# A change to a kernel

A Trainium2 kernel in Tile. Each change is traced through the code before it is run; then its result is given, and at the end why.

## The inputs

From the reference program:

~~~python
D_MODEL = 1024
BATCH = 1
SEQ = 1024
DEPTH = 1
CHUNK = 64
HEAD_DIM = 64
M_HEADS = 4
R_HEADS = 6
W_HEADS = 6
M_WIDTH = M_HEADS * HEAD_DIM
R_WIDTH = R_HEADS * HEAD_DIM
W_WIDTH = W_HEADS * HEAD_DIM
MIX_WIDTH = M_WIDTH + R_WIDTH + W_WIDTH
CONV_WIDTH = 4
W_LORA = 64
A_LORA = 64
G_LORA = 128
D_FF = -(-8 * D_MODEL // (3 * 256)) * 256
M_COLS = 4 * M_WIDTH + 2 * M_HEADS
R_COLS = 4 * R_WIDTH
W_COLS = 3 * W_WIDTH + W_LORA + A_LORA + G_LORA
P_COLS = M_COLS + R_COLS + W_COLS
RMS_EPS = 1e-6
HEAD_LN_EPS = 1e-5
RWKV_LN_EPS = 64e-5
ROPE_BASE = 10000.0
M_INIT = -1e30
kernel_name = "hybrid_mlstm_retention_rwkv7_trunk"
_first_inputs = setup_inputs
_narrow_inputs = setup_inputs
~~~

The reference program's inputs, by name, type and shape:

~~~text
x: float32 [1, 1024, 1024]
w_in: float32 [1, 1024, 3976]
ln1_g: float32 [1, 1024]
ln2_g: float32 [1, 1024]
lnf_g: float32 [1024]
m_conv: float32 [1, 4, 512]
m_b_i: float32 [1, 4]
m_b_f: float32 [1, 4]
m_ln_g: float32 [1, 256]
rw_mu: float32 [1, 1408]
rw_w0: float32 [1, 384]
rw_w_up: float32 [1, 64, 384]
rw_a0: float32 [1, 384]
rw_a_up: float32 [1, 64, 384]
rw_g_up: float32 [1, 128, 384]
rw_k_k: float32 [1, 384]
rw_k_a: float32 [1, 384]
rw_r_k: float32 [1, 384]
rw_ln_g: float32 [1, 384]
rw_ln_b: float32 [1, 384]
w_out: float32 [1, 1024, 1024]
w_gate: float32 [1, 1024, 2816]
w_up: float32 [1, 1024, 2816]
w_down: float32 [1, 2816, 1024]
~~~

## The kernel

This version passes the check below. Parts that the changes do not touch are left out, as marked.

~~~python
import math
from contextlib import ExitStack, nullcontext
from itertools import chain
import numpy as np
import concourse.bass as bass
import concourse.tile as tile
from concourse import mybir
from concourse._compat import with_exitstack
F32 = mybir.dt.float32
F32R = mybir.dt.float32r
AF = mybir.ActivationFunctionType
ALU = mybir.AluOpType
# ... lines 13 to 15 left out
P = 128
T = 1024
D = 1024
HF = 512
KT = 8
DH = 64
NC64 = 16
D_FF = 2816
FT = D_FF // P
# ... lines 25 to 38 left out
for _name, _w in (
    ("ident", 128), ("bones", 128), ("ind", 2), ("mask_k", 64), ("mask_r", 64), ("reset", 128), ("causal", 128), ("center", 128),
# ... lines 41 to 46 left out
def trunk_kernel(ctx: ExitStack, tc: tile.TileContext, a: dict, out: bass.AP):
    nc = tc.nc
    V, S, G, PE, SY = nc.vector, nc.scalar, nc.gpsimd, nc.tensor, nc.sync
    const = ctx.enter_context(tc.tile_pool(name="const", bufs=1))
# ... lines 51 to 53 left out
    wp = ctx.enter_context(tc.tile_pool(name="wp", bufs=1))
    ev = ctx.enter_context(tc.tile_pool(name="ev", bufs=4))
    ps_a = ctx.enter_context(tc.tile_pool(name="ps_a", bufs=3, space=PSUM))
# ... lines 57 to 59 left out
        return ps_a.tile([P, HF], F32, name="acc", tag="acc")
    def misc_tile():
        return ps_m.tile([P, HF], F32, name="misc", tag="misc")
# ... lines 63 to 69 left out
    def cc(name):
        lo, hi = CST[name]
        return cst[:, lo:hi]
    def split_hi(hi, src, scale=1.0):
        S.activation(hi, src, AF.Copy, scale=scale)
# ... lines 75 to 77 left out
        return wp.tile([P, 528], dtype, name=name, tag=name, bufs=bufs)[:, 0:k * n].rearrange("p (k c) -> p k c", k=k)
    def w_part(src):
        raw = w_tile(*src.shape[1:], "wraw", F32, WRAW)
# ... lines 81 to 83 left out
        hi, lo = (w_tile(*raw.shape[1:], n, F32R, WHL) for n in ("whi", "wlo"))
# ... lines 85 to 90 left out
        return split_parts([w_part(src[:, k:k + 4]) for k in (0, 4)], eng)
    def three(ps, w, xh, xl, ks=range(KT)):
        for k in ks:
            hi, lo = w[k]
            PE.matmul(ps, lhsT=hi, rhs=xh[:, k, :], start=(k == 0), stop=False)
            PE.matmul(ps, lhsT=hi, rhs=xl[:, k, :], start=False, stop=False)
            dense[0] = PE.matmul(ps, lhsT=lo, rhs=xh[:, k, :], start=False, stop=(k == KT - 1)).ins
    clock, events = [10.0], {}
# ... lines 99 to 104 stand in the diff
        live = [[0.0, None, g] for g in gens + sharing]
        holder = None
        while live:
            ready = [math.inf if (holder and s is not holder and s[2] in sharing) else
                     max(s[0], events.get(s[1], math.inf)) if s[1] else s[0] for s in live]
            clock[0] = max(clock[0], min(ready))
            s = next(s for s, r in zip(live, ready) if r <= clock[0])
            with nullcontext() if s[2] in sharing or dense[0] is None else tc.issue_after(dense[0]):
                got = next(s[2], None)
            if s is holder:
                holder = None
            if got is None:
                live.remove(s)
            elif isinstance(got, str):
# ... lines 119 to 126 left out
    def rms_stats(pool, acc, ntt, tag, dst):
        ps = misc_tile()
        for t in range(ntt):
            for j, s in enumerate(acc):
# ... lines 131 to 134 left out
    def rms_expand(ps, rstd, t0, n):
        for t in range(n):
            PE.matmul(ps[:, t * P:(t + 1) * P], lhsT=rstd[:, t0 + t:t0 + t + 1].broadcast_to([P, P]),
                      rhs=ident, start=True, stop=True)
    two = (0, 1)
    ym_dram = [dram.tile([HF, 256], F32, name=f"ym_dram{h}", tag=f"ym_dram{h}") for h in two]
    yw_dram = [dram.tile([2, P, HF], F32, name=f"yw_dram{h}", tag=f"yw_dram{h}") for h in two]
    gate_dram = [dram.tile([6, P, HF], F32, name=f"gate_dram{h}", tag=f"gate_dram{h}") for h in two]
    add_dram = [dram.tile([3, P, HF], F32, name=f"add_dram{h}", tag=f"add_dram{h}") for h in two]
    mqk_dram = [dram.tile([4, P, HF], F32, name=f"mqk_dram{h}", tag=f"mqk_dram{h}") for h in two]
    v_dram = [dram.tile([HF, 2048], F32, name=f"v_dram{h}", tag=f"v_dram{h}") for h in two]
# ... lines 146 to 150 left out
    def rows_of(q):
        return slice(q * 64, (q + 1) * 64)
    big = ctx.enter_context(tc.tile_pool(name="big", bufs=2))
    ph1 = ctx.enter_context(ExitStack())
    sb = ph1.enter_context(tc.tile_pool(name="sb", bufs=1, reuse_waits="tile"))
    at = ph1.enter_context(tc.tile_pool(name="at", bufs=1, reuse_waits="tile"))
    NT = 9
    LAT, CHAIN, INV, ATT, NORM, MIX = (1.2, 1.6), 3.4, 28.0, 4.0, 4.0, 1.6
    def tmp(shape=None, name="t"):
        t = sb.tile([P, 520], F32, name=name, tag="t", bufs=NT)
        if shape is None:
            return t[:, 0:HF]
        n = int(np.prod(shape[1:]))
        v = t[:shape[0], 0:n]
        if len(shape) == 3:
            v = v.rearrange("p (a b) -> p a b", b=shape[2])
        return v
# ... lines 168 to 199 left out
    hw0 = const.tile([P, 3], F32, name="hw0")
# ... lines 201 to 208 left out
        S.activation(hi, xt, AF.Copy, scale=vc("ln1_g", k))
# ... lines 210 to 212 left out
        xt, acc = raw[h][:, k, :], sums[h][k % 2]
# ... lines 214 to 235 left out
        S.copy(out=RS[:, h * HF:(h + 1) * HF], in_=ps)
# ... lines 237 to 252 left out
    def proj(*tiles, ws=None, between=iter(())):
        ws = ws or [load_w(a["w_cm"][idx], V) for idx, _ in tiles]
        for h in range(2):
            for (idx, done), w in zip(tiles, ws):
# ... lines 257 to 263 left out
                yield (PART, 0.0, True) if h == 0 or w is not ws[-1] else (PART, 0.0)
# ... lines 265 to 268 left out
    carries = sb.tile([P, 11], F32, name="carry", tag="carry")
    def shift_mix(idx, alloc_p, alloc_m, done):
        carry = carries[:, idx:idx + 1]
        def mix(h, ps):
# ... lines 273 to 281 left out
            S.activation(m, p[:, 1:HF + 1], AF.Copy, scale=omu[:, idx:idx + 1])
# ... lines 283 to 286 left out
    def take_wa(h, m):
        S.activation(m[0:64, :], m[0:64, :], AF.Tanh)
        wa.append(m)
    rkv = {}
    def rwkv_proj():
        rp = lambda: tmp((P, HF + 1), "rp")
        tiles = [shift_mix(0, rp, lambda: sb.tile([P, HF], F32, name="wa", tag="wa", bufs=2), take_wa)]
        for i in range(3):
            if i:
                yield f"taken{i - 1}"
            for n, j in (("r", 2), ("k", 5), ("v", 8)):
                def take(h, m, n=n, i=i):
                    rkv[n, i, h] = m
                    if n == "v":
                        signal(f"rkv{i}{h}", 1.5)
                tiles.append(shift_mix(j + i, rp, tmp, take))
            if i == 0:
                yield from proj(*tiles[:3], ws=first, between=x_steps())
                tiles = tiles[3:]
            for tile_ in tiles:
                yield from proj(tile_)
# ... lines 308 to 310 left out
    def rwkv_prep():
        for i in range(3):
            for h in range(2):
                yield f"rkv{i}{h}"
                if i:
                    yield f"chain{i - 1}{h}"
                yield from rwkv_half(i, h, *(rkv[n, i, h] for n in "rkv"))
    def rwkv_half(i, h, r, k, v):
        ch = slice(i * P, (i + 1) * P)
        pa = misc_tile()
        PE.matmul(pa, lhsT=up[64:128, ch], rhs=wa[h][64:128, :], start=True, stop=True)
        pw = misc_tile()
# ... lines 323 to 328 stand in the diff
        S.activation(t1, kk, AF.Square)
        pn = misc_tile()
        for t in range(4):
            PE.matmul(pn[:, 2 * t:2 * t + 2], lhsT=t1[:, t * P:(t + 1) * P], rhs=cc("ind"), start=True, stop=True)
        rn = sb.tile([P, 8], F32, name="rn", tag="rn")
        V.tensor_scalar(rn, pn[:, 0:8], 1e-24, None, ALU.max)
        G.tensor_tensor(rn, rn, neghalf[:, 0:8], ALU.pow)
        yield 2.6, 4.0
        S.activation(t1, th, AF.Identity, scale=hka[:, i:i + 1], bias=oka[:, i:i + 1])
        V.tensor_tensor(k, k, t1, ALU.mult)
        V.scalar_tensor_tensor(t1, in0=r, scalar=vc("r_k", i), in1=k, op0=ALU.mult, op1=ALU.mult)
        pb = misc_tile()
        PE.matmul(pb, lhsT=cc("bones"), rhs=t1, start=True, stop=True)
        V.tensor_tensor(t1, pb, v, ALU.mult)
        S.activation(t1, t1, AF.Identity, bias=vc("ln_b", i))
        SY.dma_start(out=add_dram[h][i], in_=t1)
        X = sb.tile([P, 8, 2, 64], F32, name="X", tag="X", bufs=2)
        pt = misc_tile()
        for t in range(4):
            PE.matmul(pt[:, t * P:(t + 1) * P], lhsT=v[:, t * P:(t + 1) * P], rhs=cc("center"), start=True, stop=True)
        p4 = pt.rearrange("p (t q d) -> p t q d", t=4, q=2)
        S.copy(out=X[64:128, 1::2, 0, :], in_=p4[64:128, :, 0, :])
# ... lines 351 to 358 stand in the diff
        er = tmp((P, 8, 65), "er")
        G.memset(er[:, :, 0:1], 1.0)
        S.activation(er[:, :, 1:65], c3(cs), AF.Exp, scale=-EDEC)
        ek = cs
        S.activation(ek, cs, AF.Exp, scale=EDEC)
        if h:
            signal(f"taken{i}", 3.0)
        yield 2.0, 6.0
        pe = misc_tile()
        for t in range(4):
            for q in range(2):
                PE.matmul(pe[rows_of(q), t * P:(t + 1) * P],
                          lhsT=rn[:, 2 * t + q:2 * t + q + 1].broadcast_to([P, 64]), rhs=ident,
# ... lines 372 to 375 left out
        E = big.tile([P, 8, 2, 256], F32, name="E", tag="E")
        kb = sb.tile([P, 8, 2, 64], F32, name="kb", tag="kb")
        for q in range(2):
            rows = rows_of(q)
            V.tensor_tensor(kb[rows, :, q, :], c3(th)[rows], c3(ek)[rows], ALU.mult)
            V.tensor_tensor(kb[rows, :, 1 - q, :], c3(k)[rows], c3(ek)[rows], ALU.mult)
            V.tensor_tensor(E[rows, :, q, 128:192], c3(kk)[rows], er[rows, :, 0:64], ALU.mult)
            G.tensor_tensor(E[rows, :, q, 192:256], c3(r)[rows], er[rows, :, 1:65], ALU.mult)
# ... lines 384 to 394 stand in the diff
                msk = cc("mask_k").unsqueeze(1).broadcast_to([P, 4, 64])
                V.tensor_tensor(E[orow, cs4, q, 192:256], g4[rows, :, 0:64], msk[rows], ALU.mult)
                V.tensor_tensor(E[orow, cs4, q, 128:192], g4[orow, :, 0:64], msk[orow], ALU.mult)
                V.tensor_tensor(E[:, cs4, q, 64:128], g4[:, :, 64:128],
                                cc("mask_r").unsqueeze(1).broadcast_to([P, 4, 64]), ALU.mult)
        dl = sb.tile([P, 8], F32, name="dl", tag="dl", bufs=3)
        G.tensor_copy(dl, er[:, :, 64])
        inv = rwkv_inverse_issue(i, h, E)
        hv_E[i, h] = E, inv
        signal(f"ab{i}{h}", 3.0)
        yield 2.2, 4.0
        V.tensor_tensor(kb, kb, er[:, :, 64:65].unsqueeze(3).broadcast_to([P, 8, 2, 64]), ALU.mult)
        for c0 in range(0, 8, 4):
            pt = misc_tile()
            for c in range(4):
                PE.transpose(out=pt[:, c * P:(c + 1) * P], in_=kb[:, c0 + c, :, :].rearrange("p a t -> p (a t)"),
                             identity=ident)
            S.copy(out=E[:, c0:c0 + 4, :, 0:64], in_=pt.rearrange("p (c q d) -> p c q d", c=4, q=2))
        hv[i, h] = dict(E=E, X=X, dl=dl)
        signal(f"prep{i}{h}", 1.0)
        yield 1.0, 1.0
    blk = lambda q, b: slice((1 - q) * 64 + b * 32, (1 - q) * 64 + b * 32 + 32)
    col = lambda b: slice(192 + b * 32, 224 + b * 32)
    lane = lambda g: slice(32 * g, 32 * g + 32)
    def rwkv_inverse_issue(i, h, E):
        ab_d = dram.tile([2, 2, 8, 32, 32], F32, name="ab_d", tag=f"ab_d{i}{h}")
        for q in range(2):
            for b in range(2):
                SY.dma_start(out=ab_d[b, q].rearrange("c s t -> s c t"), in_=E[blk(q, b), :, q, col(b)])
        return ab_d
    def rwkv_inverse():
        for i in range(3):
            for h in range(2):
                yield f"ab{i}{h}"
                E, ab_d = hv_E[i, h]
                MN = sb.tile([P, 32, 32], F32, name="MN", tag="MN")
                R = sb.tile([P, 8, 32], F32, name="R", tag="R")
                SY.dma_start(out=MN, in_=ab_d.rearrange("b q c s t -> (b q c) (s t)").unsqueeze(0).broadcast_to([4, 32, 1024]))
# ... lines 433 to 436 left out
                with late(V):
                    V.tensor_tensor(tv, mf[:, 34:34 + 15 * 66:66].unsqueeze(2).broadcast_to([P, 15, 32]), MN[:, 2:31:2], ALU.mult)
                V.tensor_tensor(MN[:, 1:30:2], MN[:, 1:30:2], tv, ALU.add)
                for u in range(1, 31, 2):
                    n, w = (u + 4) // 4, 31 - u
                    tv = sb.tile([P, 256], F32, name="rt", tag="tq", bufs=2)[:, 0:2 * n * w].rearrange("p (s j t) -> p s j t", j=2, t=w)
                    V.tensor_tensor(tv, R[:, 0:n, u:u + 2].unsqueeze(3).broadcast_to([P, n, 2, w]),
                                    MN[:, u:u + 2, u + 1:32].unsqueeze(1).broadcast_to([P, n, 2, w]), ALU.mult)
# ... lines 445 to 449 left out
                for g in range(4):
                    G.memset(rf[lane(g), g::36], 1.0)
                SY.dma_start(out=r_d.rearrange("b q c (j g) t -> g (b q c) j t", g=4), in_=R)
                T11, Q = (sb.tile([P, 8, 32], F32, name="tq", tag="tq", bufs=2) for _ in two)
                for q in range(2):
                    for b in range(2):
                        SY.dma_start(out=E[blk(q, b), :, q, col(b)], in_=r_d[b, q].rearrange("c s t -> s c t"))
                yield 0.0, 9.0
# ... lines 458 to 463 stand in the diff
                    for q in range(2):
                        PE.matmul(q3[blk(q, 1), c, :], lhsT=E[blk(q, 0), c, q, col(1)], rhs=T11[blk(q, 0), c, :],
                                  start=True, stop=True)
                for q in range(2):
                    S.copy(out=Q[blk(q, 1)], in_=q3[blk(q, 1)])
                for c in range(8):
                    for q in range(2):
                        PE.matmul(r3[blk(q, 0), c, :], lhsT=Q[blk(q, 1), c, :], rhs=E[blk(q, 1), c, q, col(1)],
                                  start=True, stop=True)
                for q in range(2):
                    S.copy(out=E[blk(q, 0), :, q, col(1)], in_=r3[blk(q, 0)])
                signal(f"inv{i}{h}", 2.5)
                yield 1.7, 3.0
    def rwkv_chain():
        for i in range(3):
            yield from rwkv_chain_pair(i)
    def rwkv_chain_pair(i):
        st = None
        for h in range(2):
            yield f"inv{i}{h}"
            yield f"prep{i}{h}"
            E, X, dl = (hv[i, h][n] for n in ("E", "X", "dl"))
            for c in range(8):
                if c == 7 and h == 0:
                    yield f"prep{i}1"
                if c % 4 == 0:
                    if len(yws) > 1:
                        yield f"out{len(yws) - 2}"
                    yw = sb.tile([P, 4, 64], F32, name="yw", tag="yw", bufs=2)
                    var = sb.tile([P, 4], F32, name="yvar", tag="yvar", bufs=2)
                first, last = h == 0 and c == 0, h == 1 and c == 7
                if first:
                    st = sb.tile([P, 64], F32, name="st", tag="st", bufs=2)
                    G.memset(st, 0.0)
                    for q in range(2):
                        G.memset(X[rows_of(q), 0, q, :], 0.0)
                chn = chain_tile()
                pm = sb.tile([P, 64], F32, name="pm", tag="pm", bufs=2)
                for q in range(2):
                    PE.matmul(chn[rows_of(1 - q), 0:64], lhsT=E[:, c, q, 128:192], rhs=X[:, c, q, :],
                              start=True, stop=True, skip_group_check=True)
                S.copy(out=pm, in_=chn[:, 0:64])
                yield 0.4, LAT[0]
                for q in range(2):
                    PE.matmul(chn[rows_of(q), 64:128], lhsT=E[rows_of(1 - q), c, q, 192:256], rhs=pm[rows_of(1 - q), :],
                              start=False, stop=True, skip_group_check=True)
                for q in range(2):
                    d, o = rows_of(q), rows_of(1 - q)
                    PE.matmul(chn[o, 192:256], lhsT=E[d, c, q, 192:256], rhs=st[d, :], start=False, stop=False,
                              skip_group_check=True)
# ... lines 514 to 516 left out
                for q in range(2):
                    if not last:
                        PE.matmul(chn[rows_of(q), 128:192], lhsT=E[:, c, q, 0:64], rhs=X[:, c, q, :], start=False, stop=True,
                                  skip_group_check=True)
                for q in range(2):
                    PE.matmul(chn[rows_of(1 - q), 192:256], lhsT=E[:, c, q, 64:128], rhs=X[:, c, q, :], start=False, stop=True,
                              skip_group_check=True)
                if not last:
                    nX, n = (X, c + 1) if c < 7 else (hv[i, 1]["X"], 0)
                    nst = sb.tile([P, 64], F32, name="st", tag="st", bufs=2)
# ... lines 527 to 551 left out
                    gate = lambda: sb.tile([P, 256], F32, name="gate", tag="gate", bufs=2)
# ... lines 553 to 578 left out
    def rwkv_gate():
        gup = a_tile("gup")
        SY.dma_start(out=gup, in_=a["g_up"])
        def take(h, s):
            S.activation(s, s, AF.Tanh, scale=0.5)
            V.tensor_scalar(s, s, 0.5, 0.5, ALU.mult, ALU.add)
            for i in range(3):
                pg = misc_tile()
                PE.matmul(pg, lhsT=gup[:, i * P:(i + 1) * P], rhs=s, start=True, stop=True)
                for w in range(2):
                    g = etmp(name="g")
                    S.activation(g, pg, AF.Copy, scale=1.0 if w else vc("ln_g", i))
                    SY.dma_start(out=gate_dram[h][3 * w + i], in_=g)
# ... lines 592 to 616 left out
    def tok_proj(g, ts=range(KT)):
# ... lines 618 to 630 left out
        for t in ts:
# ... lines 632 to 635 left out
                rot = at.tile([P, P], F32, name="rot", tag="rot", bufs=2)
# ... lines 637 to 647 left out
            elif g in (2, 3, 4):
                v4, o4 = (z.rearrange("p (h x d) -> p h x d", x=2, d=32) for z in (vt, o))
                cs = rot.rearrange("p (w x d) -> p w x d", w=2, x=2)
# ... lines 651 to 673 left out
    def a_tile(name, n=384, parts=P):
        return at.tile([P, 384], F32, name=name, tag="a", bufs=11)[0:parts, 0:n]
    def mlstm_gates():
# ... lines 677 to 684 left out
        V.scalar_tensor_tensor(t0, in0=gf, scalar=-1.0, in1=gf, op0=ALU.mult, op1=ALU.min)
        S.activation(t0, t0, AF.Exp)
        S.activation(t0, t0, AF.Ln, bias=1.0)
        V.scalar_tensor_tensor(t0, in0=gf, scalar=0.0, in1=t0, op0=ALU.min, op1=ALU.subtract)
        V.tensor_tensor_scan(gf, data0=ones, data1=t0, initial=0.0, op0=ALU.mult, op1=ALU.add)
        V.tensor_tensor(gg, gi, gf, ALU.subtract)
        V.tensor_tensor_scan(t1, data0=ones, data1=gg, initial=M_INIT, op0=ALU.mult, op1=ALU.max)
# ... lines 692 to 712 left out
        S.activation(gf, gf, AF.Exp, scale=-1.0)
        S.activation(gi, t1, AF.Exp, scale=-1.0, bias=mpl)
        S.activation(t0, gg, AF.Exp, bias=ng)
        V.tensor_scalar(t0, t0, 0.125, None, ALU.mult)
        dec = at.tile([32, 1], F32, name="dec", tag="dec")
        S.activation(dec, mpl, AF.Exp, bias=ng)
        d_d = dram.tile([32], F32, name="d_d", tag="d_d")
        SY.dma_start(out=d_d.unsqueeze(1), in_=dec)
        decr = at.tile([P, 8, 2], F32, name="decr", tag="decr")
        dfull = at.tile([P, 32], F32, name="dfull", tag="dfull")
        SY.dma_start(out=dfull, in_=d_d.unsqueeze(0).broadcast_to([P, 32]))
        dv = dfull.rearrange("r (c p q) -> r q c p", q=2, p=2)
        for q in range(2):
            S.copy(out=decr[rows_of(q)], in_=dv[rows_of(q), q])
        tok = at.tile([P, 4, 8, 4], F32, name="gtok", tag="gtok")
        pt = misc_tile()
        for w, z in enumerate((gg, gf, gi, t0)):
            PE.transpose(out=pt[:, w * 32:(w + 1) * 32], in_=z, identity=ident[0:32, 0:32])
        S.copy(out=tok, in_=pt[:, 0:P].rearrange("p (w c h) -> p w c h", w=4, c=8))
        mg.update(g_d=g_d, decr=decr, gs=tok[:, 0], emr=tok[:, 1], iw=tok[:, 2], sw=tok[:, 3])
    CS, RR = {}, {}
    def head_norm(y, n, eps, sq, gate):
        S.activation(sq, y, AF.Square)
        var = sb.tile([P, 8], F32, name="var", tag="var", bufs=2)[:, 0:n]
# ... lines 737 to 739 left out
    def norm_factor(y, var, n, eps):
        V.tensor_scalar(var, var, 1.0 / 64, eps, ALU.mult, ALU.add)
        G.tensor_tensor(var, var, neghalf[:, 0:n], ALU.pow)
        G.tensor_tensor(y, y, var.unsqueeze(2).broadcast_to([P, n, 64]), ALU.mult)
    def chunk_of(c):
        return c // 4, slice((c % 4) * P, (c % 4) * P + P)
    def mlstm_load(c):
        h2, sl = chunk_of(c)
        qT, kT = (a_tile("mq", 256).rearrange("p (k t) -> p k t", k=2) for _ in two)
        for z, k0 in ((qT, 0), (kT, 2)):
            SY.dma_start(out=z, in_=mqk_dram[h2][k0:k0 + 2, :, sl].rearrange("k p t -> p k t"))
        MV = a_tile("MV", 260).rearrange("p (h d) -> p h d", h=4)
# ... lines 752 to 754 left out
        for q in range(2):
            w = a_tile("w", 256).rearrange("p (h t) -> p h t", h=2)
            SY.dma_start(out=w, in_=mg["g_d"][4 * c + q:4 * c + 4:2, :].unsqueeze(0).broadcast_to([P, 2, P]))
            ws.append(w)
        return qT, kT, MV, ws
    def mlstm_weights(c, ws):
        for q, w in enumerate(ws):
            G.tensor_tensor(w, w, cc("causal").unsqueeze(1).broadcast_to([P, 2, P]), ALU.add)
    def mlstm_exps(c, ws):
        for q, w in enumerate(ws):
            for p in range(2):
                hd = 2 * p + q
                S.activation(w[:, p, :], w[:, p, :], AF.Exp, scale=-1.0, bias=mg["gs"][:, c, hd:hd + 1])
    def mlstm_chunk(c, qT, kT, MV, ws):
        h2, sl = chunk_of(c)
        og = a_tile("og", 256)
        SY.dma_start(out=og, in_=v_dram[h2][sl, 256:512])
        hh = a_tile("hh", 260).rearrange("p (h d) -> p h d", h=4)
        scores = [misc_tile() for _ in two]
        for p in range(2):
            for q, pss in enumerate(scores):
# ... lines 776 to 789 stand in the diff
            if c:
                V.tensor_tensor(dst, p4[:, 1], mg["iw"][:, c, q::2].unsqueeze(2).broadcast_to([P, 2, 65]), ALU.mult)
                V.tensor_tensor(dst, dst, p4[:, 0], ALU.add)
            else:
                V.tensor_copy(dst, p4[:, 0])
        if c < KT - 1:
            pk = misc_tile()
            for p in range(2):
                PE.transpose(out=pk[:, p * P:(p + 1) * P], in_=kT[:, p, :], identity=ident)
            ks = a_tile("mks", 256).rearrange("p (h d) -> p h d", d=64)
            V.tensor_tensor(ks, pk[:, 0:256].rearrange("p (h d) -> p h d", d=64),
                            mg["sw"][:, c, :].unsqueeze(2).broadcast_to([P, 4, 64]), ALU.mult)
            pc = misc_tile()
            p3 = pc[:, 0:130].rearrange("p (a e) -> p a e", a=2)
            for p in range(2):
                for q in range(2):
                    PE.matmul(p3[rows_of(q), p, :], lhsT=ks[:, 2 * p + q, :], rhs=MV[:, 2 * p + q, :], start=True, stop=True)
            nw = at.tile([P, 2, 65], F32, name="CS", tag="CS", bufs=2)
            if c == 0:
                S.copy(out=nw, in_=p3)
            else:
                for p in range(2):
                    V.scalar_tensor_tensor(nw[:, p, :], in0=CS["t"][:, p, :], scalar=mg["decr"][:, c, p:p + 1],
                                           in1=p3[:, p, :], op0=ALU.mult, op1=ALU.add)
            CS["t"] = nw
        return hh, og
    def mlstm_finish(c, hh, og):
# ... lines 817 to 819 left out
        V.scalar_tensor_tensor(dn, in0=hh[:, :, 64], scalar=-1.0, in1=hh[:, :, 64], op0=ALU.mult, op1=ALU.max)
        V.tensor_tensor(dn, dn, mg["emr"][:, c, :], ALU.max)
        V.reciprocal(dn, dn)
        V.tensor_tensor(y, y, dn.unsqueeze(2).broadcast_to([P, 4, 64]), ALU.mult)
        head_norm(y, 4, 1e-5, a_tile("ysq", 256).rearrange("p (h d) -> p h d", d=64), og.rearrange("p (h d) -> p h d", d=64))
        SY.dma_start(out=ym_dram[h2][sl].rearrange("p (h d) -> p h d", d=64), in_=y)
    def ret_load(c):
        h2, sl = chunk_of(c)
        tiles = []
        for w in range(3):
            z = a_tile("rqkv"[0] + "qkv"[w])
            SY.dma_start(out=z, in_=v_dram[h2][sl, 512 + 384 * w:896 + 384 * w])
            tiles.append(z)
        return tiles
    def ret_chunk(c, qt, kt, RV):
        h2, sl = chunk_of(c)
        qkT = []
        for z in (qt, kt):
            pk = misc_tile()
            for p in range(3):
                PE.transpose(out=pk[:, p * P:(p + 1) * P], in_=z[:, p * P:(p + 1) * P], identity=ident)
            zT = a_tile("rT").rearrange("p (k t) -> p k t", k=3)
            S.copy(out=zT, in_=pk[:, 0:384].rearrange("p (k t) -> p k t", k=3))
            qkT.append(zT)
        qT, kT = qkT
        y = a_tile("ry").rearrange("p (h d) -> p h d", d=64)
        scores = [misc_tile() for _ in two]
        for p in range(3):
# ... lines 848 to 867 stand in the diff
            pr = misc_tile()
            p3 = pr[:, 0:192].rearrange("p (a e) -> p a e", a=3)
            for p in range(3):
                for q in range(2):
                    hd = slice((2 * p + q) * 64, (2 * p + q) * 64 + 64)
                    PE.matmul(p3[rows_of(q), p, :], lhsT=kt[:, hd], rhs=RV[:, hd], start=True, stop=True)
            nw = at.tile([P, 3, 64], F32, name="RR", tag="RR", bufs=2)
            if c:
                V.tensor_tensor(nw, p3, RR["t"], ALU.add)
                V.tensor_tensor(nw, nw, cc("cdec").unsqueeze(2).broadcast_to([P, 3, 64]), ALU.mult)
            else:
                V.tensor_tensor(nw, p3, cc("cdec").unsqueeze(2).broadcast_to([P, 3, 64]), ALU.mult)
            RR["t"] = nw
        return (y,)
    def ret_finish(c, y):
        h2, sl = chunk_of(c)
        rg = a_tile("rg").rearrange("p (h d) -> p h d", d=64)
        SY.dma_start(out=rg, in_=v_dram[h2][sl, 1664:2048].rearrange("p (h d) -> p h d", d=64))
        head_norm(y, 6, 1e-5, a_tile("ysq").rearrange("p (h d) -> p h d", d=64), rg)
    def ret_store(c, y):
        h2, sl = chunk_of(c)
        yh, yl = yT[h2]
        pt = misc_tile()
        for p in range(3):
            PE.transpose(out=pt[:, p * P:(p + 1) * P], in_=y[:, 2 * p:2 * p + 2, :].rearrange("p h d -> p (h d)"), identity=ident)
        p3 = pt[:, 0:384].rearrange("p (k t) -> p k t", k=3)
        split_hi(yh[:, 2:5, sl], p3)
        split_lo(yl[:, 2:5, sl], p3, yh[:, 2:5, sl])
    yT, x2, sqa2, h2h, h2l = [], [], [], [], []
    x2_dram = [dram.tile([KT, P, HF], F32, name=f"x2_dram{h}", tag=f"x2_dram{h}") for h in two]
    def norms():
        for h in range(2):
            yield f"mlstm{h}"
            yield f"proj{h}"
            yh, yl = yT[h]
            for t in range(0, 4, 2):
                ym = tmp((P, 2, 256), "ym")
                SY.dma_start(out=ym, in_=ym_dram[h][t * P:(t + 2) * P].rearrange("(t p) c -> p t c", p=P))
                yield 0.0, 4.0
                for k in range(2):
                    pt = misc_tile()[:, 0:256]
                    for j in range(2):
                        PE.transpose(out=pt[:, j * P:(j + 1) * P], in_=ym[:, j, k * P:(k + 1) * P], identity=ident)
                    sl = slice(t * P, (t + 2) * P)
                    S.activation(yh[:, k, sl], pt, AF.Copy, scale=vc("m_ln_g", k))
# ... lines 913 to 915 left out
            for i in range(2):
                yield f"out{4 * i + 2 * h + 1}"
                yw = tmp(name="ywt")
# ... lines 919 to 924 left out
            yield f"ret{h}"
            signal(f"normed{h}", 2.0)
    def out_tile(h, d, w, between=iter(()), after=None):
# ... lines 928 to 936 left out
        def rest():
            if d == 0:
                sqa2.append(etmp(name="sqa2"))
# ... lines 940 to 944 left out
            S.activation(x[:, d, :], r, AF.Copy, scale=vc("ln2_g", d))
        if after is None:
            rest()
        else:
            after.append(rest)
    def load_residual(h):
        x2.append(big.tile([P, KT, HF], F32, name=f"x2_{h}", tag="E"))
        for d in range(KT):
            SY.dma_start(out=x2[h][:, d, :], in_=a["xT"][:, d, h * HF:(h + 1) * HF])
    def out_proj():
        yield "normed0"
        load_residual(0)
        for d in range(KT):
            w = load_w(a["w_out"][d])
            for n, _ in enumerate(out_tile(0, d, w)):
# ... lines 960 to 963 left out
    def second_norm(h, after=1):
        for _ in range(after):
# ... lines 966 to 968 left out
        for _ in range(4):
            yield
        pr = misc_tile()
        rms_expand(pr, rs, 0, 4)
        S.copy(out=RS[:, h * HF:(h + 1) * HF], in_=pr)
    def fillers():
        yield from rwkv_gate()
        yield from tok_proj(0)
        for j in range(4):
            yield from mlstm_proj(j)
        gates = mlstm_gates()
        next(gates)
        for n, got in enumerate(tok_proj(1)):
# ... lines 982 to 985 left out
        for g in range(2, 5):
            yield from tok_proj(g)
        for h in range(2):
            for g in range(5, 8):
                yield from tok_proj(g, range(4 * h, 4 * h + 4))
                if g == 6:
                    signal(f"qkv_r{h}", 5.0)
            yT.append([act.tile([P, KT, HF], F32R, name="act", tag="act") for _ in two])
            signal(f"proj{h}", 5.0)
    def attention():
        def weigh(t, args):
            if len(args) == 4:
                with late(G):
                    mlstm_weights(t, args[-1])
        def exps(t, args):
# ... lines 1001 to 1008 stand in the diff
            yield start
            args, before = load(ts.start), None
            yield 0.0, 6.0
            weigh(ts.start, args)
# ... lines 1013 to 1019 stand in the diff
                if t < ts.stop - 1:
                    weigh(t + 1, args)
                if store and before:
                    yield f"proj{t // 4}"
                    store(t - 1, *before)
                    yield 0.4, 0.0
                finish(t, *y)
                yield 0.0, NORM
                if t < ts.stop - 1:
                    exps(t + 1, args)
# ... lines 1030 to 1040 left out
    with ExitStack() as ph3:
        sb = ph3.enter_context(tc.tile_pool(name="sb3", bufs=1, reuse_waits="tile"))
# ... lines 1043 to 1069 left out
        def product(ps, n, w, start, stop, between=iter(())):
            hi_x, lo_x = op[n]
            for k in range(4):
                hi, lo = w[k]
                PE.matmul(ps, lhsT=hi, rhs=hi_x[:, k, :], start=(start and k == 0), stop=False, skip_group_check=True)
                PE.matmul(ps, lhsT=hi, rhs=lo_x[:, k, :], start=False, stop=False, skip_group_check=True)
                PE.matmul(ps, lhsT=lo, rhs=hi_x[:, k, :], start=False, stop=(stop and k == 3), skip_group_check=True)
# ... lines 1077 to 1193 left out
        def take(h, g, parts=None):
            gs = GROUPS[g]
            act_tile = lambda: act.tile([P, KT, HF], F32R, name="act", tag="act")
            if parts is None or parts.start == 0:
                ah[h, "t", g] = [new() for new in ((act_tile, act_tile), (act2_tile, act2_tile), (act2_tile, act_tile))[g]]
            hi, lo = ah[h, "t", g]
            for f in range(gs.start, gs.stop, 4)[parts or slice(None)]:
                here = [y for y in range(f, min(f + 4, gs.stop)) if h == 0 and y in DIRECT]
                n = min(4, gs.stop - f) - len(here)
                if n:
                    if (h, f) not in fetched:
                        fetch(h, f, n)
                    r = fetched.pop((h, f))
                parts = [(f + z, 2, r[:, z:z + 2, :]) for z in range(0, n, 2)] + [(y, 1, direct[y].unsqueeze(1)) for y in here]
                for y, m, src in parts:
                    o = slice(y - gs.start, y - gs.start + m)
                    split_hi(hi[:, o, :], src)
                    split_lo(lo[:, o, :], src, hi[:, o, :])
                    for z in range(m):
                        ah[h, y + z] = hi[:, o.start + z, :], lo[:, o.start + z, :]
        x3 = {}
        def final(h, sl, sqa):
            n = sl.stop - sl.start
            yield
            rs = sb.tile([P, 4], F32, name="rsc", tag="rsc", bufs=2)
            rms_stats(sb, sqa, n // P, "c", rs)
            yield
            pr = misc_tile()
# ... lines 1222 to 1230 left out
        def down(h, d, sl):
            box = {}
            def mult(f0, w):
# ... lines 1234 to 1237 left out
                for z, (hi, lo) in enumerate(w):
# ... lines 1239 to 1242 left out
                    PE.matmul(ps, lhsT=lo, rhs=hi_a[:, sl], start=False, stop=(f == FT - 1))
                    if z % 2:
                        next(ends[0], None)
                if h == 0 and d == KT - 1 and f0 + 4 in (8, 16, 24):
                    take(1, f0 // 8)
                if f0 + 4 < FT:
# ... lines 1249 to 1253 left out
                if d == 0:
                    sqa3[h] = sb.tile([P, HF], F32, name="sqa3", tag="pre", bufs=2 * NPRE)
                sqa = sqa3[h][:, sl]
                sq = etmp(sl.stop - sl.start, "sq3") if d else sqa
                S.activation(sq, x, AF.Square)
                if 0 < d < KT - 1:
                    V.tensor_tensor(sqa, sqa, sq, ALU.add)
                if d == KT - 1:
                    for _ in ends[0]:
# ... lines 1263 to 1269 stand in the diff
        hi0, lo0 = (act.tile([P, KT, HF], F32R, name="act", tag="act") for _ in two)
        t15, t15l, t6 = (act2_tile() for _ in range(3))
        op.update({1: (hi0[:, 0:4], lo0[:, 0:4]), 2: (hi0[:, 4:8], lo0[:, 4:8]), 5: (t15[:, 0:4], t15l[:, 0:4]),
                   3: (t15[:, 4:8], t15l[:, 4:8]), 6: (t6[:, 0:4], t6[:, 4:8])})
        w = load_w(a["w_out"][0])
        between = chain(second_norm(0, 4), first_half())
        held = []
        for d in range(KT):
            ahead = load_w(a["w_out"][d + 1]) if d < KT - 1 else None
            for _ in out_tile(1, d, w, between, held if d == KT - 1 else None):
                pass
            w = ahead
            if d in two:
# ... lines 1283 to 1288 left out
        t7, t4 = (act.tile([P, KT, HF], F32R, name="act", tag="act") for _ in two)
# ... lines 1290 to 1296 left out
        for j in range(NPRE):
            ws = [load_w(raw[2 * j]) for raw in raws]
            ps = []
            for m in two:
                ps.append(acc_tile())
                product(ps[m], 1, ws[m][0:4], True, True, steps)
                pre[j, m] = sb.tile([P, HF], F32, name="pre", tag="pre", bufs=2 * NPRE)
                copy = S.copy(out=pre[j, m], in_=ps[m])
                if j == m == 0:
                    with tc.issue_after(copy.ins):
# ... lines 1307 to 1309 left out
            for m in two:
# ... lines 1311 to 1317 left out
        items = [item for pair, _ in pairs for item in pair]
        last = len(items)
        every = slice(0, HF)
        for h in two:
            for d in range(KT):
                parts = [every] if h == 0 or d < KT - 1 else [slice(0, 256), slice(256, HF)]
                for sl in parts:
                    items += down(h, d, sl)
        ready = []
        for i in range(len(items) + AHEAD):
            if i < len(items):
                ready.append(items[i][0]())
            i -= AHEAD
            if i < 0:
                continue
            items[i][1](ready[i])
# ... lines 1334 to 1343 stand in the diff
        for _ in ends[0]:
            pass
def _constants():
    f = np.float32
    c = np.zeros((P, NCST), f)
    def put(name, val):
        lo, hi = CST[name]
        c[:, lo:hi] = np.asarray(val, f).reshape(P, hi - lo)
# ... lines 1352 to 1358 left out
    put("reset", np.broadcast_to((np.arange(128) % 64 != 0)[None, :], (P, P)))
    put("center", np.eye(P) - ((p[:, None] // 64) == (p[None, :] // 64)) / 64.0)
    put("causal", np.where(p[:, None] <= p[None, :], 0.0, 1e30))
# ... lines 1362 to 1368 left out
    rot = np.concatenate([cos, cos, -sin, sin], axis=1).reshape(KT, P, P).transpose(1, 0, 2)
    return c, np.ascontiguousarray(rot, f)
def _layout(inp):
    g = {k: np.asarray(v) for k, v in inp.items()}
# ... lines 1373 to 1389 left out
    for n in ("w_gate", "w_up"):
        ar[n] = np.ascontiguousarray(g[n][0].reshape(KT, P, FT, P).transpose(2, 1, 0, 3))
    ar["w_down"] = np.ascontiguousarray(g["w_down"][0].reshape(FT, P, KT, P).transpose(2, 1, 0, 3))
# ... lines 1393 to 1425 left out
~~~

## The check

Each version is built for the chip and then run in the instruction-level simulator with its race detector on. The run must end, and the outputs must be finite and agree with the reference within bounds. A version can fail by a data race, a semaphore race, a deadlock, NaN or inf, wrong values, a read of memory that it has not written, or a refusal by the build. The simulator fills memory that was never written with NaN and refuses most reads of bytes that still belong to an earlier tile. Tile gives a tile its slot at its first write; tiles of one tag take their slots in the order in which the code first writes them, while other ready work may be reordered; a deadlock over slots is found when the kernel is built.

## Change 1, to the kernel above

~~~diff
--- before.py
+++ after.py
@@ -99,6 +99,12 @@
     def late(eng):
         return tc.issue_after(next(i for i in reversed(nc.cur_bb.bb.instructions) if i.engine == eng.engine))
     dense = [None]
+    def alternate(*rows):
+        prev = None
+        for pair in zip(*rows):
+            with nullcontext() if prev is None else tc.issue_after(prev):
+                for mm in pair:
+                    prev = mm().ins
     def signal(name, after=0.0):
         events[name] = clock[0] + after
     def weave(gens, sharing):
@@ -323,6 +329,8 @@
         PE.matmul(pw, lhsT=up[0:64, ch], rhs=wa[h][0:64, :], start=True, stop=True)
         th = tmp(name="th")
         S.activation(th, pa, AF.Tanh, scale=0.5, bias=ha0[:, i:i + 1])
+        cs = sb.tile([P, HF], F32, name="cs", tag="cs")
+        S.activation(cs, pw, AF.Tanh, scale=0.5, bias=hw0[:, i:i + 1])
         kk = tmp(name="kk")
         S.activation(kk, k, AF.Copy, scale=vc("k_k", i))
         t1 = tmp(name="t1")
@@ -351,8 +359,6 @@
         S.copy(out=X[0:64, 0::2, 1, :], in_=p4[0:64, :, 1, :])
         S.copy(out=X[64:128, 0::2, 0, :], in_=p4[0:64, :, 0, :])
         S.copy(out=X[0:64, 1::2, 1, :], in_=p4[64:128, :, 1, :])
-        cs = tmp(name="cs")
-        S.activation(cs, pw, AF.Tanh, scale=0.5, bias=hw0[:, i:i + 1])
         V.tensor_scalar(cs, cs, 0.5, 0.5, ALU.mult, ALU.add)
         for z in (slice(z, z + P) for z in range(0, HF, P)):
             V.tensor_tensor_scan(cs[:, z], data0=cc("reset"), data1=cs[:, z], initial=0.0, op0=ALU.mult, op1=ALU.add)
@@ -384,11 +390,9 @@
         yield 1.2, 7.0
         for c0 in range(0, 8, 4):
             grams = [misc_tile().rearrange("p (c x) -> p c x", c=4) for _ in two]
-            for c in range(4):
-                for q, g4 in enumerate(grams):
-                    rows = rows_of(q)
-                    PE.matmul(g4[:, c, :], lhsT=kb[rows, c0 + c, :, :].rearrange("p a t -> p (a t)"),
-                              rhs=E[rows, c0 + c, q, 128:256], start=True, stop=True)
+            gram = lambda q, c: PE.matmul(grams[q][:, c, :], lhsT=kb[rows_of(q), c0 + c, :, :].rearrange("p a t -> p (a t)"),
+                                          rhs=E[rows_of(q), c0 + c, q, 128:256], start=True, stop=True)
+            alternate(*([lambda q=q, c=c: gram(q, c) for c in range(4)] for q in two))
             for q, g4 in enumerate(grams):
                 rows, orow = rows_of(q), rows_of(1 - q)
                 cs4 = slice(c0, c0 + 4)
@@ -458,6 +462,7 @@
                 for q in range(2):
                     with late(V):
                         V.transpose(out=T11[blk(q, 0)], in_=E[blk(q, 0), :, q, col(0)])
+                yield 0.0, 1.5
                 pqr = misc_tile()
                 q3, r3 = (pqr[:, z:z + 256].rearrange("p (c t) -> p c t", c=8) for z in (0, 256))
                 for c in range(8):
@@ -776,14 +781,15 @@
                 rows = rows_of(q)
                 PE.matmul(pss[:, p * P:(p + 1) * P], lhsT=kT[rows, p, :], rhs=qT[rows, p, :], start=True, stop=True)
         for q, pss in enumerate(scores):
-            rows = rows_of(q)
             V.scalar_tensor_tensor(ws[q], in0=pss[:, 0:256].rearrange("p (a b) -> p a b", a=2), scalar=0.125, in1=ws[q],
                                    op0=ALU.mult, op1=ALU.mult)
-            po = misc_tile()
-            p4 = po[:, 0:260].rearrange("p (w a e) -> p w a e", w=2, a=2)
-            if c:
-                for p in range(2):
-                    PE.matmul(p4[:, 1, p, :], lhsT=qT[rows, p, :], rhs=CS["t"][rows, p, :], start=True, stop=True)
+        yield 0.6, 1.4
+        p4s = [misc_tile()[:, 0:260].rearrange("p (w a e) -> p w a e", w=2, a=2) for _ in two]
+        if c:
+            carried = lambda q, p: PE.matmul(p4s[q][:, 1, p, :], lhsT=qT[rows_of(q), p, :], rhs=CS["t"][rows_of(q), p, :],
+                                             start=True, stop=True)
+            alternate(*([lambda q=q, p=p: carried(q, p) for p in range(2)] for q in two))
+        for q, p4 in enumerate(p4s):
             for p in range(2):
                 PE.matmul(p4[:, 0, p, :], lhsT=ws[q][:, p, :], rhs=MV[:, 2 * p + q, :], start=True, stop=True)
             dst = hh[:, q::2, :]
@@ -848,20 +854,21 @@
             for q, pss in enumerate(scores):
                 rows = rows_of(q)
                 PE.matmul(pss[:, p * P:(p + 1) * P], lhsT=kT[rows, p, :], rhs=qT[rows, p, :], start=True, stop=True)
-        for q, pss in enumerate(scores):
-            rows = rows_of(q)
-            sw = a_tile("rsw").rearrange("p (a t) -> p a t", a=3)
-            V.scalar_tensor_tensor(sw, in0=cc("causal").unsqueeze(1).broadcast_to([P, 3, P]), scalar=1.0,
+        sws = []
+        for pss in scores:
+            sws.append(a_tile("rsw").rearrange("p (a t) -> p a t", a=3))
+            V.scalar_tensor_tensor(sws[-1], in0=cc("causal").unsqueeze(1).broadcast_to([P, 3, P]), scalar=1.0,
                                    in1=pss[:, 0:384].rearrange("p (a j) -> p a j", a=3), op0=ALU.is_lt, op1=ALU.mult)
-            po = misc_tile()
-            p3 = po[:, 0:192].rearrange("p (a e) -> p a e", a=3)
-            if c:
-                for p in range(3):
-                    PE.matmul(p3[:, p, :], lhsT=qT[rows, p, :], rhs=RR["t"][rows, p, :], start=(p == 0), stop=False,
-                              skip_group_check=True)
+        yield 1.4, 1.4
+        p3s = [misc_tile()[:, 0:192].rearrange("p (a e) -> p a e", a=3) for _ in two]
+        if c:
+            carried = lambda q, p: PE.matmul(p3s[q][:, p, :], lhsT=qT[rows_of(q), p, :], rhs=RR["t"][rows_of(q), p, :],
+                                             start=(p == 0), stop=False, skip_group_check=True)
+            alternate(*([lambda q=q, p=p: carried(q, p) for p in range(3)] for q in two))
+        for q, p3 in enumerate(p3s):
             for p in range(3):
                 hd = 2 * p + q
-                PE.matmul(p3[:, p, :], lhsT=sw[:, p, :], rhs=RV[:, hd * 64:hd * 64 + 64], start=(c == 0), stop=True,
+                PE.matmul(p3[:, p, :], lhsT=sws[q][:, p, :], rhs=RV[:, hd * 64:hd * 64 + 64], start=(c == 0), stop=True,
                           skip_group_check=True)
             V.tensor_tensor(y[:, q::2, :], p3, cc("qdec")[:, q::2].unsqueeze(2).broadcast_to([P, 3, 64]), ALU.mult)
         if c < KT - 1:
@@ -1001,8 +1008,8 @@
             if len(args) == 4:
                 with late(S):
                     mlstm_exps(t, args[-1])
-        mlstm = ("mlstm", 4.2, mlstm_load, mlstm_chunk, mlstm_finish, None)
-        ret = ("ret", 5.0, ret_load, ret_chunk, ret_finish, ret_store)
+        mlstm = ("mlstm", 3.0, mlstm_load, mlstm_chunk, mlstm_finish, None)
+        ret = ("ret", 3.6, ret_load, ret_chunk, ret_finish, ret_store)
         for (name, cost, load, chunk, finish, store), start, ts in (
             (mlstm, "qkv_m", range(KT)), (ret, "qkv_r0", range(4)), (ret, "qkv_r1", range(4, KT)),
         ):
@@ -1013,7 +1020,7 @@
             yield 0.0, 2.0
             exps(ts.start, args)
             for t in ts:
-                y = chunk(t, *args)
+                y = yield from chunk(t, *args)
                 if t < ts.stop - 1:
                     args = load(t + 1)
                 yield cost, ATT
@@ -1263,7 +1270,7 @@
                         pass
                     ends[0] = final(h, sl, [sqa, sq])
             return [(lambda f=f: w_split(w_part(a["w_down"][d][:, f:min(f + 4, FT)])), lambda w, f=f: mult(f, w))
-                    for f in range(0, FT, 4)]
+                    for f in ((0, 4, 8, 16, 12, 20) if (h, d) == (0, 0) else range(0, FT, 4))]
         ends = [iter(())]
         pairs = [wino(j, m) for j in range(FT // 2) for m in two]
         load_residual(1)
@@ -1334,10 +1341,9 @@
             ready[i] = None
             if i == last - 9:
                 fetch(0, 0)
-            if i in (last - 5, last - 4):
-                take(0, i - last + 5)
-            elif i in (last - 1, last + 1):
-                take(0, 2, slice((i - last + 1) // 2, (i - last + 1) // 2 + 1))
+            for n, (g, z) in {last - 5: (0, 0), last - 4: (1, 0), last - 1: (2, 0), last: (1, 1), last + 1: (2, 1)}.items():
+                if i == n:
+                    take(0, g, slice(z, z + 1) if g else None)
             if i == last - 1:
                 for h in two:
                     x3[h] = big.tile([P, KT, HF], F32, name="x3", tag="E")
~~~

### Trace

1. The hunks in order.
 - `alternate(*rows)`: new helper that zips rows of closures and puts each pair in `tc.issue_after(prev)`.
 - `rwkv_half`: `cs` moves from tag "t" (NT = 9) to its own tag "cs", `[P, 512]` F32, bufs 1, in `sb`. The Tanh that reads `pw` moves up beside the one that reads `pa`.
 - Gram matmuls: same 8 per `c0`, issued through `alternate` into the two `grams` banks.
 - `rwkv_inverse`: `yield 0.0, 1.5` before `pqr`.
 - `mlstm_chunk`: a yield, both `p4s` misc tiles taken together, carried matmuls alternated.
 - `ret_chunk`: the same with `sws`, `p3s`, tag "a".
 - Weave costs 4.2 to 3.0 and 5.0 to 3.6; `y = yield from chunk(t, *args)`.
 - `down`: (0, 0) takes f in the order 0, 4, 8, 16, 12, 20.
 - Main loop: `take` calls at last-5, last-4, last-1, last, last+1.

2. `alternate`. In the first pair `prev is None`, so `nullcontext()` applies. Afterwards `prev = mm().ins` is the last matmul of the previous pair, and both matmuls of the next pair get a NoSync edge to it. Each edge points to an instruction already traced on the same engine, as does the outer `tc.issue_after(dense[0])`. Could they close a cycle? Every edge goes backwards in trace order, so they cannot by themselves. The helper is a plain local, defined before any caller runs.

3. The closures. `[lambda q=q, c=c: gram(q, c) for c in range(4)]` binds q and c as defaults, and is expanded before `alternate` starts. `gram` reads `c0`, `grams`, `kb`, `E` at call time, inside the same `c0` trip. Order for c0 = 0: (q0,c0), (q1,c0), (q0,c1), and so on to (q1,c3), the same sequence as the removed loops. Slices: `kb[rows_of(q), c0 + c]` is 64 rows by 128 columns, the rhs `128:256` is 128 columns, and the output is `[128, 128]` in one bank. The later `for q, g4 in enumerate(grams)` rebinds `rows` itself. Nothing dangles.

4. Row tiles and banks. q = 0 contracts rows 0-63 and q = 1 rows 64-127, so neighbours may overlap in the array. The Trainium skill's PSUM page says different row tiles must not write one bank at once. `grams[0]` and `grams[1]` are separate misc tiles, each `[P, 512]` F32 = 2048 bytes, one full bank. The same holds for `p4s` and `p3s`. Within one bank every carried matmul uses one row tile. Then a K = 128 matmul follows into that bank; for q = 0 the old order put it directly after the carried ones, and now q = 1's stand between. The TensorE page states that matmuls complete in program order. No new pair of partial row tiles shares a bank.

5. `cs`. Written by `S.activation(cs, pw, AF.Tanh, ...)` right after the `pw` matmul. First later use: `V.tensor_scalar(cs, cs, 0.5, 0.5, ...)`. Then the scan in four 128-column slices, `er` through `c3(cs)`, and `ek = cs` with Exp in place; the last printed readers are the `kb` products. `pw` is no longer held across `yield 2.6, 4.0`, so misc pressure falls. Can one slot jam? `rwkv_prep` runs the six halves in sequence. Half (0,1) writes cs only after the code has traced (0,0)'s `kb` products, which depend on nothing from (0,1). The slot frees.

6. Type of `cs`: previously the view `t[:, 0:HF]`, now a tile. `rearrange` is called on tiles elsewhere (`pt.rearrange`), and tiles are passed directly to engine calls (`pm`, `rn`). Shape `[128, 512]` is the same. Space: 512 × 4 = 2048 bytes more per partition while ph1 is open. NT stays 9. Constants, weight pools and `act` bufs are left out, so the total cannot be formed.

7. Tag "t" has one claimant fewer per half (`th`, `kk`, `t1`, `er` remain). The order of the others within the generator is unchanged, and nine slots serve fewer live tiles. Cross-generator order may shift with the new clock values. Norms takes `ym` only after `mlstm{h}` and `proj{h}`. Fewer holders make a jam less likely than before.

8. Inverse yield. T11 is written by the two V transposes before `yield 0.0, 1.5`; Q is first written afterwards by `S.copy(out=Q[blk(q, 1)], ...)`. Tag "tq" (bufs 2) is shared with `rt` of the same generator, so the order remains T11, Q, next trip's `rt`. The yield lies outside the `with late(V)` block, so no issue_after context leaks into other generators. `pqr` is allocated after the yield and no misc tile is held over it.

9. mLSTM chunk, c = 0. The scores are written, then both `V.scalar_tensor_tensor(ws[q], ...)` read them before the yield, so no bank is held over it. After it, `p4s` are two misc tiles; `if c` is false; the ws matmuls write `p4[:, 0, p, :]`, and the c = 0 branch copies only `p4[:, 0]`. The unwritten `p4[:, 1]` is not read. c = 3: carried (q0,p0), (q1,p0), (q0,p1), (q1,p1), each start and stop True, then the ws matmuls, also start True. A start clears bits and not data, so finished outputs stay. Two misc tiles at once is what `scores` already needs. c = 7 skips the state update. `CS["t"]` changes only in this generator. `rows` is still set in the score loop, but later lines use `rows_of`.

10. Retention chunk, c = 3. In bank q: p = 0 start True clears the bank, p = 1, 2 start False overwrite on clear bits, then the value matmuls with start False add on set bits. Does alternation disturb the order p = 0 first in each bank? zip gives (q0,p0), (q1,p0), (q0,p1), (q1,p1), (q0,p2), (q1,p2), the edges hold each pair behind the last matmul of the previous one, and within one bank Tile keeps queue order. The two banks keep separate bits. At c = 0 each value matmul has start True and is complete alone. Sums agree with the old ones.

11. Tag "a", 11 slots, in retention: qt, kt, RV (3), two rT (5), two rsw (7), previous y (8), y (9). `y` is now first written after both rsw; 9 fit. The next load takes 3 more. They can wait for rT and rsw, whose readers are matmuls already issued and waiting on nothing later. The previous y goes at `store(t - 1, *before)`. In mLSTM: 5 args, og, hh = 7, then mks 8; next load 5 after old args free. No cycle appears.

12. Generators. Both chunks now contain a yield and return `hh, og` or `(y,)`; `y = yield from chunk(t, *args)` receives that tuple, and `finish(t, *y)` spreads it as before. The yielded tuples have the same (cost, latency) form as the others. Slots and semaphores are still assigned by Tile from the trace.

13. Down order. FT = 22, and pairs give last = 22. Item 22 is f 0, 23 is 4, 24 is 8, 25 is 16, 26 is 12, 27 is 20. The block holding f = 0 stays first and f = 21 last, so `stop=(f == FT - 1)` still closes the group, and `if f0 + 4 < FT` is true for every block but 20. The start line is left out; f 0 first suits a start on f = 0. Weight loads use the same list, so w matches f.

14. Takes. The group bounds are left out, but `f0 + 4 in (8, 16, 24)` with `f0 // 8` implies 0-7, 8-15, 16-21. After item 17: group 0 whole. After 18: group 1 part 0 (f 8), which allocates since `parts.start == 0`. After 21: group 2 part 0 (f 16). After 22: group 1 part 1 (f 12), reusing `ah[h, "t", 1]`. After 23: group 2 part 1 (f 20). Consumers: 24 reads f 8, 25 reads 16, 26 reads 12, 27 reads 20, each after its take. Did the earlier order matter for allocation? Groups still allocate 0, 1, 2 at the same trips. Rebinding `parts` inside the loop comes after the range was sliced. Any direct tiles of f 12 live four items longer; their pool is left out. A take after `x3` is allocated already occurred for f 20.

15. Weighing. No printed line gives a wrong value, an unwritten read or an unordered access. What remains is a slot jam from the shifted weave order, or 2 KiB of unseen space. The riskiest new access is the reordered read of `ah` for f 16 before f 12, closed by the takes at last-1 and last. The forecast is a pass.

Verdict before the run: it passes the check (chance of passing: 85 in 100).

### Result

The version passed the check. It also gave the right result on a Trainium2 chip.

## Why change 1 passed

A near version deadlocked:

~~~text
DeadlockException: Deadlock detected!
Tile t1_2396 (needed by I-2397, InstActivation from kernel.py::337) is waiting for a slot of tag 't' of pool 'sb' (bufs=9); all of that tag's slots are held by cs_2392, kk_2394, t_1296, t_1352, t_1396, t_1477, t_1543, t_1648, th_2390.
Tile gate_2431 (needed by I-2433, InstDMACopy from kernel.py::559) is waiting for a slot of tag 'gate' (without tag= or offset=, a tile's tag is its name) of pool 'sb' (bufs=2); all of that tag's slots are held by gate_1962, gate_1966.
[cut]
~~~

From that version to this one:

~~~diff
--- before.py
+++ after.py
@@ -330,5 +330,5 @@
         th = tmp(name="th")
         S.activation(th, pa, AF.Tanh, scale=0.5, bias=ha0[:, i:i + 1])
-        cs = tmp(name="cs")
+        cs = sb.tile([P, HF], F32, name="cs", tag="cs")
         S.activation(cs, pw, AF.Tanh, scale=0.5, bias=hw0[:, i:i + 1])
         kk = tmp(name="kk")
~~~

The rule is Tile's slot allocation, confirmed by the message: a tile first written needs a free slot of its tag. Tag "t" has NT = 9. The near version wrote `cs = tmp(name="cs")` beside `th`, before `kk` and `t1`. Its message lists nine holders: `cs_2392`, `kk_2394`, `th_2390` and six tiles named `t`, and `t1_2396` waits as the tenth. The six are likely the r, k and v mixes from `shift_mix`, whose allocator `tmp` gives the default name `t`; `r`, `k` and `v` are still read after `t1` is first written. `cs` is read last by the `kb` products, which need `k` multiplied by `t1`, so it cannot free a slot for `t1`.

The one line that differs, `cs = sb.tile([P, HF], F32, name="cs", tag="cs")`, takes `cs` out of that tag: six plus `th`, `kk`, `t1` is exactly nine. The kernel before the change used tag "t" for `cs` too, but wrote it only after the `SY.dma_start(out=add_dram[h][i], in_=t1)` and after the matmuls reading `v`, so those two slots could free. The wait on `gate_2431` is likely a consequence; the message does not name its link.

The single "cs" slot recycles because `rwkv_prep` runs its halves one after another.

The trace in hindsight. The forecast was right. Steps 5 and 7 decided it: `cs` has its own slot, and tag "t" loses a claimant. They never counted the peak, six held tiles plus `th`, `kk`, `t1` = 9 of 9, nor saw that the early write alone needed this tag. Step 15 did name a slot jam, but only from the shifted weave order, and called the reordered `ah` read the riskiest new access; the near run shows that the tag given to the early `cs` was the risk, and it jams when `t1` needs a slot.

Step 13's "pairs give last = 22" rests on left-out lines: there are 22 pairs, but `last = len(items)`, and the items per pair are not printed. The takes are set relative to `last`, so the order of reads in step 14 holds anyway. The group bounds there were inferred, and step 6 left space open; the result shows that the space suffices and is consistent with those bounds.

To carry over. When a temporary's first write is moved earlier within a tag that is nearly full, count the tiles of that tag still to be read at the next allocation, including those other generators hand over, and compare with `bufs`.
